# A change to a kernel

A Trainium2 kernel in raw Bass. Each change is traced through the code before it is run; then its result is given, and at the end why.

## The inputs

From the reference program:

~~~python
D_MODEL = 2048
BATCH = 1
SEQ = 512
DEPTH = 1
DEC_BATCH = 8
DEC_SEQ = 8
PAST_LEN = 2048
PAGE_SIZE = 128
HEAD_DIM_A = 64
N_HEADS_A = D_MODEL // 128
N_KV_A = N_HEADS_A // 4
GROUP_A = N_HEADS_A // N_KV_A
WINDOW = 128
ATTN_BLOCK = 128
N_HEADS_R = 8
DK_R = D_MODEL // (4 * N_HEADS_R)
DV_R = 2 * DK_R
RET_CHUNK = 128
PEER_HEADS = 8
N_KEYS = 128
N_EXPERTS = N_KEYS * N_KEYS
PEER_TOPK = 16
D_KEY = 256
D_KEY_HALF = D_KEY // 2
PEER_BLOCK = 128
PLE_DIM = 256
ROPE_THETA = 10000.0
EPS = 1e-6
NEG_INF = -1e30
IN_SIZES = (N_HEADS_A * HEAD_DIM_A, N_KV_A * HEAD_DIM_A, N_KV_A * HEAD_DIM_A,
            N_HEADS_R * DK_R, N_HEADS_R * DK_R, N_HEADS_R * DV_R, N_HEADS_R * DV_R,
            D_MODEL, D_MODEL)
IN_COLS = sum(IN_SIZES)
kernel_name = "hybrid_swa_retention_peer_step"
_drawn_inputs = setup_inputs
def setup_inputs(seed: int = 0) -> dict:
    key = jax.random.key(seed)
    ks = jax.random.split(key, 24)
    f = jnp.float32
    nrm = lambda k, shape, s=1.0: jax.random.normal(k, shape, f) * s
    gain = lambda k, shape: 1.0 + 0.02 * jax.random.normal(k, shape, f)
    return {
        "x_prompt": nrm(ks[0], (BATCH, SEQ, D_MODEL)),
        "x_sample": nrm(ks[1], (DEC_BATCH, DEC_SEQ, D_MODEL)),
        "cache_k_win": nrm(ks[2], (DEPTH, DEC_BATCH, WINDOW, N_KV_A, HEAD_DIM_A)),
        "cache_v_win": nrm(ks[3], (DEPTH, DEC_BATCH, WINDOW, N_KV_A, HEAD_DIM_A)),
        "state_ret": nrm(ks[4], (DEPTH, DEC_BATCH, N_HEADS_R, DK_R, DV_R)),
        "p_prompt": nrm(ks[5], (DEPTH, BATCH, SEQ, PLE_DIM)),
        "p_sample": nrm(ks[6], (DEPTH, DEC_BATCH, DEC_SEQ, PLE_DIM)),
        "ln1": gain(ks[7], (DEPTH, D_MODEL)),
        "w_in": nrm(ks[8], (DEPTH, D_MODEL, IN_COLS), D_MODEL ** -0.5),
        "attn_sinks": nrm(ks[9], (DEPTH, N_HEADS_A), 0.5),
        "ln_ret": gain(ks[10], (DEPTH, N_HEADS_R * DV_R)),
        "w_branch_attn": nrm(ks[11], (DEPTH, N_HEADS_A * HEAD_DIM_A, D_MODEL), (N_HEADS_A * HEAD_DIM_A) ** -0.5),
        "w_branch_ret": nrm(ks[12], (DEPTH, N_HEADS_R * DV_R, D_MODEL), (N_HEADS_R * DV_R) ** -0.5),
        "w_out": nrm(ks[13], (DEPTH, D_MODEL, D_MODEL), D_MODEL ** -0.5),
        "ln2": gain(ks[14], (DEPTH, D_MODEL)),
        "w_peer_query": nrm(ks[15], (DEPTH, D_MODEL, PEER_HEADS * D_KEY), D_MODEL ** -0.5),
        "peer_sub_keys": nrm(ks[16], (DEPTH, 2, N_KEYS, D_KEY_HALF), D_KEY_HALF ** -0.5),
        "peer_u": nrm(ks[17], (DEPTH, N_EXPERTS, D_MODEL), D_MODEL ** -0.5),
        "peer_v": nrm(ks[18], (DEPTH, N_EXPERTS, D_MODEL), PEER_HEADS ** -0.5),
        "ln_ple": gain(ks[19], (DEPTH, D_MODEL)),
        "w_ple_gate": nrm(ks[20], (DEPTH, D_MODEL, D_MODEL), D_MODEL ** -0.5),
        "w_ple_proj": nrm(ks[21], (DEPTH, PLE_DIM, D_MODEL), PLE_DIM ** -0.5),
        "ln_final": gain(ks[22], (D_MODEL,)),
    }
def setup_inputs(seed=0):
    import zlib
    import numpy as np
    out = dict(_drawn_inputs(seed))
    spreads = {}
    factors = {'attn_sinks': 31.979, 'ln_ret': 11.412, 'ln_ple': 200.0, 'ln_final': 22.543, 'ln2': 9.599}
    for name, (base, spread) in spreads.items():
        noise = np.random.default_rng([zlib.crc32(name.encode()), seed]).standard_normal(out[name].shape)
        drawn = base * np.exp(spread * noise) if base else spread * noise
        out[name] = __import__('jax').numpy.asarray(drawn.astype(out[name].dtype))
    for name, factor in factors.items():
        out[name] = (out[name] * factor).astype(out[name].dtype)
    return out
~~~

## The kernel

This version passes the check below. Parts that the changes do not touch are left out, as marked.

~~~python
from contextlib import ExitStack, contextmanager
import numpy as np
import concourse.bass as bass
from concourse import mybir
F32 = mybir.dt.float32
F32R = mybir.dt.float32r
U32 = mybir.dt.uint32
ALU = mybir.AluOpType
ACT = mybir.ActivationFunctionType
AX = mybir.AxisListType
P = 128
D = 2048
KD = D // P
NP_TOK, NB_S, NS_S = 512, 8, 8
T = NP_TOK + NB_S * NS_S
# ... lines 16 to 20 left out
PH, NK, TOPK = 8, 128, 16
# ... lines 22 to 24 left out
N_FEAT = 28
# ... lines 26 to 31 left out
B_BR = B_IN + (N_FEAT + N_SPILL) * 2
B_O = B_BR + KD * 2
B_Q = B_O + KD * 2
B_U = B_Q + KD * 2
NCHUNK = NK
GRP = 4
NG = NCHUNK // GRP
GT = 32
# ... lines 40 to 46 stand in the diff
UG = 4 * ND
B_PG = B_U + 2 * NCHUNK
N_BLOCKS = B_PG + 36
W_V = B_U + 2 * NCHUNK
NV = 8 * NG
SKIP = NV
A_IN, A_BR = 0, N_FEAT
# ... lines 54 to 67 left out
        self.eng, self.sem, self.n, self.loops = eng, sem, 0, []
    def did(self, ins):
        ins.then_inc(self.sem, 1)
        self.n += 1
    def wait(self, back=0):
        v = self.n - back
        for reg, per in self.loops:
            v = reg * per + v
        self.eng.wait_ge(self.sem, v)
# ... lines 77 to 85 left out
def at_step(base, loops, scale=1):
    v = base
    for reg, per in loops:
        v = reg * (per * scale) + v
    return v
def halves(ap):
    return ap.rearrange("p (a b) -> p a b", a=2)
def build(nc, d, o):
    ctx = ExitStack()
    with ctx:
        base = (nc.sbuf_base + 63) // 64 * 64
        limit = base + nc.sbuf_bytes_remaining - 64
        def at(name, shape, dt, offset):
            size = 4
            for s in shape[1:]:
                size *= s
            assert offset % 4 == 0 and base + offset + size <= limit, (name, offset, size, limit - base)
            return nc.alloc_sbuf_tensor_at(name, shape, dt, offset=base + offset)
        def run(start, *items):
            out = []
            for name, shape, dt in items:
                out.append(at(name, shape, dt, start))
                size = 4
                for s in shape[1:]:
                    size *= s
                start += (size + 31) // 32 * 32
            return out, start
        TB = T * 4
        (raw, whi, wlo), e = run(0, ("w_raw", [P, 2, 8, P], F32), ("w_hi", [P, 2, 8, P], F32R),
                                 ("w_lo", [P, 2, 8, P], F32R))
        (ones, ident, swap, iota, lns, ln_ret, sink_q, nsink_q, sink_r, nsink_r, sub_k, cdec, rms_m, rstd), e = run(
            e, ("ones", [P, P], F32), ("ident", [P, P], F32), ("swap", [P, P], F32), ("iota", [P, P], F32),
            ("lns", [P, 4, KD], F32), ("ln_ret_c", [P, HR], F32), ("sink_q", [P, 8, 2], F32),
            ("nsink_q", [P, 8, 2], F32), ("sink_r", [P, 1], F32), ("nsink_r", [P, 1], F32),
            ("sub_k", [P, 2, NK], F32), ("cdec", [P, 2, 4], F32), ("rms_m", [P, T], F32), ("rstd", [P, T], F32))
# ... lines 121 to 123 left out
        rM = rA + KD * TB
        rH = rA + 38 * TB
        rZ = rH + 32 * TB
# ... lines 127 to 129 left out
        (sq, hf), _ = run(rZ, ("sq", [P, 2, T], F32), ("hf", [P, 4, T], F32))
# ... lines 131 to 140 left out
        (spill, stg), _ = run(rA + 34 * TB, ("spill", [P, 2, T], F32), ("stg", [P, 2, T], F32))
        (att, s_prompt, mkd), _ = run(
            rA + 36 * TB, ("att", [P, 2, 2, P], F32), ("s_prompt", [P, 4, P], F32), ("mkd", [P, HR, NB_S], F32))
# ... lines 144 to 147 left out
        (cross, intra, qs), _ = run(rZ, ("cross", [P, 4, 192], F32), ("intra", [P, HR, P], F32),
                                    ("qs", [P, NB_S, 2, 4 * NS_S], F32))
# ... lines 150 to 156 left out
        (ck, cv, mask_c), _ = run(rR, ("ck", [P, 2, 2, P], F32), ("cv", [P, 2, 256], F32), ("mask_c", [P, P], F32))
        s0 = [at(f"s0_{t}", [P, NB_S, P], F32, offset) for t, offset in enumerate((rK, rS, rS + 4096, rR))]
        (gn_sq, head_h), _ = run(rZ, ("gn_sq", [P, 2, T], F32), ("head_h", [P, HR, HR], F32))
        gn_g = [at(f"gn_g{u}", [P, 2, T], F32, offset) for u, offset in enumerate((rK, rS))]
        gn_var, gn_root = rms_m, rstd
        (oa_hi, or_hi), e = run(rT, ("oa_hi", [P, 8, T], F32R), ("or_hi", [P, 8, T], F32R))
        assert e <= rA + 34 * TB
        oa_lo = at("oa_lo", [P, 8, T], F32R, rA)
        or_lo = at("or_lo", [P, 8, T], F32R, rA + 10 * TB)
        g_ab = at("g_ab", [P, 2, 2, T], F32, rA + 34 * TB)
        (br_t,), _ = run(rZ, ("br_t", [P, 3, T], F32))
        (qf, work, tv, ti, wv, wi, comb, hot, bv, bi, bab, bf, gij, gmx), e = run(
            rM, ("qf", [P, 2, T], F32), ("work", [P, TT, NK], F32), ("tv", [P, TT, 16, TOPK], F32),
            ("ti", [P, TT, 16, TOPK], F32), ("wv", [P, TT, TOPK], F32), ("wi", [P, TT, TOPK], U32),
# ... lines 171 to 179 stand in the diff
            ("oh_i", [P, 2, 4, P], F32))
        g_st = at("g_st", [P, 2, NK, GT], F32, rM)
        (a_hi, a_lo, g_in), e = run(rM, ("a_hi", [P, 2, GRP, TD], F32R), ("a_lo", [P, 2, GRP, TD], F32R),
                                    ("g_in", [P, 2, ND, GRP, GT], F32))
# ... lines 184 to 196 stand in the diff
        (p_hi, p_lo, proj, sg), _ = run(rM, ("p_hi", [P, 2, T], F32R), ("p_lo", [P, 2, T], F32R),
                                        ("proj", [P, KD, T], F32), ("sg", [P, 2, T], F32))
        p_raw = at("p_raw", [P, 2, T], F32, rZ + 4 * TB)
        PS = ctx.enter_context(nc.psum_tensor("PS", [P, 8, 512], F32))
# ... lines 201 to 204 left out
        names = """raw0 raw1 hi lo used free_a free_b vt const ones x0 x1 x2 x3 x_again s0 s0_out gn0 gn1 gab0 gab1 gin0 gin1
            p p_done spill0 spill1 gput0 gput1 out win_out kv_out sp_out chain passed passed_pe passed_act
            sq sqm ms rt hf hhi h_done rot rotf rope tr_k tr_v trf_k trf_v
            as_mm as_m as_e as_p as_t as_tc as_o as_of bs_mm bs_m bs_e bs_p bs_t bs_tc bs_o bs_of
            rt_mm rt_at rt_qx rt_o rt_of rt_sf ro_c st_mm st_at st_kb st_o st_of st_s st_sf
# ... lines 210 to 216 stand in the diff
        s_hi, s_lo, s_used, s_free_a, s_free_b = S["hi"], S["lo"], S["used"], S["free_a"], S["free_b"]
        block = ctx.enter_context(nc.Block())
        @block.sync
        def _(sp):
            def loads(b0, b1, skip=0):
                with sp.Fori(0, (b1 - b0) // 2) as i:
                    for u in range(2):
                        sp.wait_ge(s_lo, i * 2 + (b0 + u - 1))
                        sp.dma_start(raw[:, u].rearrange("p m c -> p (m c)"), d["w"][i * 2 + (b0 + u + skip)]
                                     ).then_inc(s_raw[u], 16)
            def value_load(b, loops=()):
                bl = [(r, 8 * n) for r, n in loops]
                sp.dma_start(v_slot(b)[0].rearrange("p m c -> p (m c)"), d["w"][at_step(W_V + b, bl)]
                             ).then_inc(S[f"v_raw{b % 4}"], 16)
            def gated_inputs(g, u, loops=()):
                sp.dma_start(gl[:, u], d["asp"][bass.ds(at_step(GRP * g, [(r, GRP * n) for r, n in loops]), GRP), :, 0:TD]
                             .rearrange("c p t -> p c t")).then_inc(S[f"gl{u}"], 16)
                sp.dma_start(g_in[:, u].rearrange("p b i t -> p b (i t)"),
                             d["g_scr"][0:ND, :, bass.ds(at_step(GRP * g, [(r, GRP * n) for r, n in loops]), GRP)]
                             .rearrange("b j i t -> j b (i t)")).then_inc(S[f"gin{u}"], 16)
            for u in range(2):
                sp.dma_start(raw[:, u].rearrange("p m c -> p (m c)"), d["w"][u]).then_inc(s_raw[u], 16)
# ... lines 239 to 245 stand in the diff
            loads(B_PG - 16, B_PG)
            for b in range(2):
                sp.wait_ge(s_lo, B_PG + b - 1)
                value_load(b)
            sp.wait_ge(s_used, B_PG)
            for b in range(2, 4):
                value_load(b)
            for u in range(2):
                sp.wait_ge(S[f"asp{u}"], 16 * (PRE // 2))
            def values(g, loops=(), more=True):
                bl = [(r, 8 * n) for r, n in loops]
                for j in range(8):
                    if more and j == 0:
# ... lines 259 to 275 stand in the diff
                sp.wait_ge(S["h_done"], 3 * KD + 2 * n + 2)
                sp.dma_start(o["y"][:, 2 * n:2 * n + 2], x[:, 2 * n:2 * n + 2]).then_inc(S["out"], 16)
            sp.wait_ge(S["out"], 16 * (KD // 2))
            sp.wait_ge(S["win_out"], 32)
            sp.wait_ge(S["kv_out"], 32)
            sp.wait_ge(S["sp_out"], 16)
            for u in range(2):
                sp.wait_ge(S[f"spill{u}"], 16 * (N_SPILL // 2))
                sp.wait_ge(S["s0_out"], 64)
        @block.gpsimd
        def _(pool):
# ... lines 287 to 290 left out
            for dst, name in ((lns, "lns"), (ident, "ident"), (swap, "swap"), (iota, "iota"), (ln_ret, "ln_ret"), (sink_q, "sink_q"), (sink_r, "sink_r"), (sub_k, "sub_k"),
                              (cdec, "cdec")):
                pool.dma_start(dst[:], d[name]).then_inc(const, 16)
            pool.dma_start(o["kc"], d["cache_k"][:, NS_S:]).then_inc(out, 16)
            pool.dma_start(o["vc"], d["cache_v"][:, NS_S:]).then_inc(out, 16)
            for dst, name in ((mask_p, "mask_p"), (kdec, "kdec")):
                pool.dma_start(dst[:], d[name]).then_inc(S["tabf"], 16)
            pool.wait_ge(S["h_done"], KD)
            for dst, name in ((cos_t, "cos"), (sin_t, "sin")):
                pool.dma_start(dst[:], d[name]).then_inc(S["tabr"], 16)
# ... lines 301 to 317 left out
            for dst, name in ((cross, "cross"), (intra, "intra")):
                pool.dma_start(dst[:], d[name]).then_inc(S["tabn"], 16)
            pool.wait_ge(S["tr_v"], len(VALUES))
            for dst, name in ((mask_n, "mask_n"), (mkd, "mkd")):
                pool.dma_start(dst[:], d[name]).then_inc(S["smalls"], 16)
# ... lines 323 to 398 left out
            def put(t, loops=(), per=1, more=True):
                bl, tl = [(r, 4 * per) for r in loops], [(r, 2 * per) for r in loops]
                if more:
                    split(B_U + 2 * t + 2, bl)
                    split(B_U + 2 * t + 3, bl)
                pool.wait_ge(s_free_b, at_step(N_SPILL + t + 1, tl))
                pool.dma_start(d["asp"][at_step(t, tl)], gsp[:, t % 2]).then_inc(S[f"asp{t % 2}"], 16)
            pool.wait_ge(s_lo, B_U + 2)
            def puts(t0, n):
                with pool.Fori(0, n // 2) as i:
                    for u in range(2):
                        put(t0 + u, [i])
            puts(0, UA)
            with pool.Fori(0, ND // 2) as i:
                for u in range(2):
                    for c in range(4):
# ... lines 415 to 445 stand in the diff
        def _(act):
            def split(b, loops=()):
                act.wait_ge(s_raw[b % 2], at_step(16 * (b // 2 + 1), loops, 8))
                if b >= 2:
# ... lines 450 to 473 left out
            def relay(n, j):
                for m in range(2):
                    act.dma_start(v_block[n, j, m], w_value[n, j, m]).then_inc(S["relaid"], 16)
# ... lines 477 to 479 left out
            def values_turned(i):
                act.wait_ge(S["tr_v"], i + 1)
                b0 = 4 if i < len(VALUES) - 1 else 2
                dst = v_tok[:, :, i * P:(i + 1) * P] if i < 2 else vr_tok[:, :, i - 2]
                nc.scalar.activation(dst[:, 0:4], PS[:, b0, :].rearrange("p (t c) -> p t c", t=4), ACT.Copy
                                     ).then_inc(S["trf_v"], 1)
                nc.scalar.activation(dst[0:64, 4], PS[0:64, b0 + 1, 0:P], ACT.Copy).then_inc(S["trf_v"], 1)
# ... lines 487 to 619 left out
            def plain(t, loops=()):
                bl = [(r, 4) for r in loops]
                split(B_U + 2 * t + 2, bl)
                split(B_U + 2 * t + 3, bl)
# ... lines 624 to 626 left out
            with act.Fori(0, UA // 2 - 2) as i:
# ... lines 628 to 631 left out
                nc.scalar.activation(bv[0:ROWS[tt], tt], bv[0:ROWS[tt], tt], ACT.Exp).then_inc(S["ft_e"], 1)
            plain(UA - 2)
            plain(UA - 1)
            act.sem_inc(S["g_ev"], 2)
            def beside(s, c, loops=()):
# ... lines 637 to 643 stand in the diff
                    nc.scalar.activation(g_st[:, s % 2, :, 4 * n:4 * n + 4],
                                         PS[:, n % 2, :].rearrange("p (t i) -> p i t", t=4), ACT.Copy
                                         ).then_inc(S["g_ev"], 1)
                    split(B_U + 2 * t + 2 + half, bl)
                gelu_out(t, [(r, 4) for r in loops])
            for s in range(2):
                for c in range(4):
                    beside(s, c)
                    relay(N_FEAT + (4 * s + c) // 2, 6 + c % 2)
            with act.Fori(0, ND // 2 - 1) as i:
                for s in range(2):
# ... lines 655 to 661 stand in the diff
            def high(c, loops=(), group=False):
                if group:
                    act.wait_ge(S["v_used"], at_step(8 * (c // GRP - 1), [(r, 8 * n) for r, n in loops]))
                act.wait_ge(S["gat"], at_step(c + 1, [(r, GRP * n) for r, n in loops]))
                nc.scalar.activation(a_hi[:, c // GRP % 2, c % GRP], af[:, c % 2], ACT.Copy).then_inc(S["ahi"], 1)
            def value_high(b, loops=()):
                bl = [(r, 8 * n) for r, n in loops]
                act.wait_ge(S[f"v_raw{b % 4}"], at_step(16 * (b // 4 + 1), [(r, 2 * n) for r, n in loops], 16))
                if b >= 4:
                    act.wait_ge(S["v_used"], at_step(b - 3, bl))
                elif b < 2:
                    act.wait_ge(s_used, B_PG - 1 + b)
                nc.scalar.activation(v_slot(b)[1], v_slot(b)[0], ACT.Copy).then_inc(S["v_hi"], 1)
            with act.Fori(0, (NCHUNK - 4 - UA - UG - len(late)) // 2) as i:
# ... lines 676 to 687 left out
            def values(g, loops=(), more=True):
                for j in range(8):
                    if more or j < 5:
                        value_high(8 * g + j + 3, loops)
                    if more and j in (0, 2, 4, 5):
                        high(GRP * (g + 1) + (j + 1) // 2, loops, g > 0 and j == 0)
            values(0)
            with act.Fori(0, (NG - 2) // 2) as i:
                for g in range(2):
                    values(1 + g, [(i, 2)])
            values(NG - 1, more=False)
            for u in range(2):
                act.wait_ge(s_raw[u], 16 * (B_PG // 2 + 1))
                act.wait_ge(S["v_used"], NV - 3 + u)
# ... lines 702 to 708 stand in the diff
                    split(B_PG + 6 + 2 * u, [(i, 4)])
                    split(B_PG + 7 + 2 * u, [(i, 4)])
                    act.wait_ge(S["pas"], i * 2 + (u + 1))
                    nc.scalar.activation(halves(sg[:, u]), ring_b(u), ACT.Sigmoid).then_inc(s_free_b, 1)
# ... lines 713 to 722 left out
        def _(dve):
# ... lines 724 to 742 left out
            def norm(r, split_too):
# ... lines 744 to 769 left out
                else:
                    with dve.Fori(0, KD // 2) as i:
                        for u in range(2):
                            v.scalar_tensor_tensor(x[:, i * 2 + u], x[:, i * 2 + u], lns[:, r, bass.ds(i * 2 + u, 1)],
                                                   rstd[:], ALU.mult, ALU.mult).then_inc(S["h_done"], 1)
# ... lines 775 to 782 left out
            def turned(f):
                r = ROPE.index(f)
                s = DKR ** -0.5 if f >= KR else 1.0
                dst = feat[:, kept(f)]
# ... lines 787 to 792 left out
                v.tensor_tensor(dst, rot_c[:], rot_s[:], ALU.add).then_inc(S["rope"], 1)
# ... lines 794 to 802 left out
            def evicted(f):
                dve.wait_ge(s_used, 2 * f + 2)
                if f in VALUES:
# ... lines 806 to 810 left out
                    dst = stg[:, i % 2]
                else:
                    dst = feat[:, kept(f)]
                v.tensor_copy(halves(dst), ring_a(f)).then_inc(s_free_a, 1)
# ... lines 815 to 838 left out
            def a_prob(n):
# ... lines 840 to 846 left out
                v.tensor_tensor(sm[:, q, :, 0:w], sm[:, q, :, 0:w], den[:, q, 2:4].unsqueeze(2).broadcast_to([P, 2, w]),
                                ALU.mult).then_inc(S["as_p"], 1)
# ... lines 849 to 892 left out
            def state(n):
# ... lines 894 to 896 left out
                else:
                    dve.wait_ge(S["rt_o"], n + 1)
                    v.scalar_tensor_tensor(s_prompt[:, t], s_prompt[:, t], cdec[:, 0, t:t + 1], PS[:, 0, 256:256 + P],
                                           ALU.mult, ALU.add).then_inc(S["rt_sf"], 1)
                    dve.wait_ge(S["ro_c"], n + 1)
                    dst = o_r[:, 2 * t:2 * t + 2, c * P:(c + 1) * P]
                    v.tensor_tensor(dst, dst, PS[:, 2:4, P:2 * P], ALU.add).then_inc(S["rt_of"], 1)
            def retained_s(t):
# ... lines 905 to 911 left out
                v.tensor_tensor(att[0:64, t % 2, :, 0:64], PS[0:64, 0:2, 0:64], intra_s[0:64, 2 * t:2 * t + 2],
                                ALU.mult).then_inc(S["st_at"], 1)
# ... lines 914 to 920 left out
            def state_s(t):
                dve.wait_ge(S["ro_c"], 16 + t + 1)
                dst = o_r[:, 2 * t:2 * t + 2, NP_TOK:T]
                v.tensor_tensor(dst, dst, PS[:, 2:4, P:P + 64], ALU.add).then_inc(S["st_of"], 1)
                for q in range(2):
                    dve.wait_ge(S["st_s"], 2 * t + q + 1)
                    st = s0[t][:, 4 * q:4 * q + 4]
                    v.scalar_tensor_tensor(st, st, cdec[:, 1, t:t + 1],
                                           PS[:, q, :].rearrange("p (b v) -> p b v", b=4),
                                           ALU.mult, ALU.add).then_inc(S["st_sf"], 1)
            def heads():
                dve.wait_ge(S["sp_out"], 16)
                dve.wait_ge(S["st_o"], 4)
                for h in range(HR):
                    v.tensor_scalar(head_h[:, h], iota[:, 0:HR], float(h), None, ALU.is_equal).then_inc(S["gn_h"], 1)
                v.tensor_copy(pick_h[:], ident[0:HR, 0:HR].unsqueeze(2).broadcast_to([HR, HR, P])
                              ).then_inc(S["gn_h"], 1)
            def centred(h):
                dve.wait_ge(S["gn_mu"], h + 1)
                v.scalar_tensor_tensor(halves(o_r[:, h]), PS[:, 0:2, 0:TH], -1.0 / DVR, halves(o_r[:, h]),
                                       ALU.mult, ALU.add).then_inc(S["gn_dd"], 1)
            def roots():
# ... lines 943 to 954 left out
                v.scalar_tensor_tensor(root, var, 1.5, root, ALU.add, ALU.mult).then_inc(S["gn_rs"], 1)
            def scaled(p):
# ... lines 957 to 963 left out
                for h in pair:
                    ch.wait(back=1 - h % 2)
                    v.tensor_tensor(o_r[:, h], o_r[:, h], gn_g[p % 2][:, h % 2], ALU.mult).then_inc(S["gn_x"], 1)
# ... lines 967 to 1030 left out
            with dve.Fori(0, KD // 2) as i:
                for u in range(2):
                    split(B_O + 2 * u + 2, [(i, 4)])
                    split(B_O + 2 * u + 3, [(i, 4)])
                    xt = halves(x[:, i * 2 + u])
                    v.tensor_tensor(xt, xt, ring_a(u), ALU.add).then_inc(s_free_a, 1)
            dve.wait_ge(s_free_a, A_Q)
            norm(1, True)
            def query(t, loops=()):
                bl = [(r, 4) for r in loops]
# ... lines 1041 to 1080 left out
            for tt in range(TT):
# ... lines 1082 to 1105 left out
                v.tensor_tensor(bv[0:n, tt], bv[0:n, tt], gmx[0:n, tt].unsqueeze(2).broadcast_to([n, PH, TOPK]),
                                ALU.subtract).then_inc(S["ft_x"], 1)
# ... lines 1108 to 1111 left out
                for s in range(2):
# ... lines 1113 to 1120 left out
                    ch.did(v.tensor_reduce(gij[0:n, tt, 1 + s], hot[0:n], AX.X, ALU.add))
            for tt, n in enumerate(ROWS):
                dve.wait_ge(S["ft_e"], tt + 1)
                ch.did(v.tensor_reduce(gmx[0:n, tt], bv[0:n, tt], AX.X, ALU.add))
# ... lines 1125 to 1128 left out
            for tt, n in enumerate(ROWS):
                v.tensor_tensor(gij[0:n, tt, 0].rearrange("p (h k) -> p h k", h=PH), bv[0:n, tt],
                                gmx[0:n, tt].unsqueeze(2).broadcast_to([n, PH, TOPK]), ALU.mult
                                ).then_inc(S["ft_g"], 1)
            for tt, n in enumerate(ROWS):
                dve.wait_ge(S["tr_g"], tt + 1)
                v.tensor_copy(gij_t[:, tt * P:tt * P + n], PS[:, tt % 4, 0:384].rearrange("p (c t) -> p t c", c=3)[:, 0:n]
# ... lines 1136 to 1172 stand in the diff
                cl = [(r, GRP * n) for r, n in loops]
                if k == 0:
                    g = c // GRP
                    dve.wait_ge(S[f"gl{par}"], at_step(16 * (g // 2 + 1), loops, 8))
                    dve.wait_ge(S[f"gin{par}"], at_step(16 * (g // 2 + 1), loops, 8))
                if c >= 2:
                    dve.wait_ge(S["a_rdy"], at_step(c - 1, cl))
                v.tensor_tensor(af[:, c % 2].rearrange("p (b t) -> p b t", b=ND),
                                gl[:, par, k].rearrange("p (b t) -> p b t", b=ND), g_in[:, par, :, k], ALU.mult
                                ).then_inc(S["gat"], 1)
            def low(c, loops=()):
                par, k = c // GRP % 2, c % GRP
                dve.wait_ge(S["ahi"], at_step(c + 1, [(r, GRP * n) for r, n in loops]))
                v.tensor_tensor(a_lo[:, par, k], af[:, c % 2], a_hi[:, par, k].bitcast(F32), ALU.subtract
                                ).then_inc(S["a_rdy"], 1)
            def value_low(b, loops=()):
# ... lines 1189 to 1244 stand in the diff
            for k in range(2):
                hi_lo(p_raw[:, k], p_hi[:, k], p_lo[:, k]).then_inc(S["p_done"], 1)
            for q in range(4):
                for m in range(4):
                    if m < 3:
                        dve.wait_ge(S["vt"], NV + 3 * q + m + 1)
# ... lines 1251 to 1257 left out
            def ple(t, loops=(), more=True):
                bl, tl = [(r, 4) for r in loops], [(r, 2) for r in loops]
# ... lines 1260 to 1266 left out
                v.tensor_tensor(x[:, n], x[:, n], proj[:, n], ALU.add).then_inc(S["pas"], 1)
# ... lines 1268 to 1275 left out
        def _(pe):
            mm = nc.tensor.matmul
# ... lines 1278 to 1335 left out
            def keys_over(j):
                pe.wait_ge(S["rope"], ROPE.index(KR + j) + 1)
# ... lines 1338 to 1372 left out
            def a_scores(n):
# ... lines 1374 to 1376 left out
                else:
                    pe.wait_ge(s_free_a, N_FEAT)
                    pe.wait_ge(S["rope"], len(ROPE))
                k0 = max(c - 1, 0) * P
# ... lines 1381 to 1411 left out
            def b_scores(b):
# ... lines 1413 to 1417 left out
                for kv in range(KVA):
# ... lines 1419 to 1421 left out
                    rows = slice(32 * kv, 32 * kv + 32)
# ... lines 1423 to 1425 left out
            def b_turn(b):
# ... lines 1427 to 1432 left out
                pe.transpose(PS[0:64, 2, P:2 * P], sm[:, b % 2, 0, P:P + 64], ident[:]).then_inc(S["bs_t"], 1)
            def b_values(b):
# ... lines 1435 to 1440 left out
                for kv in range(KVA):
                    p, u = kv // 2, kv % 2
                    dst = PS[64 * u:64 * u + 64, 3, 32 * p:32 * p + 32]
# ... lines 1444 to 1545 left out
            for s in range(N_SLOT):
# ... lines 1547 to 1587 left out
                tile(ring_b(t), None, (s % 2, 0, 8), h_hi, h_lo, range(8 * (s % 2) + 4, 8 * (s % 2) + 8), False,
                     s % 2 == 1, at=4).then_inc(s_used, 1)
# ... lines 1590 to 1643 left out
            pe.sem_inc(S["g_mm"], 2)
            with pe.Fori(0, UG // 2) as i:
                for c in range(2):
                    t = UA + c
                    pe.wait_ge(s_free_b, i * 2 + (N_SPILL + t - 1))
                    for s in range(2):
                        pe.wait_ge(s_lo, i * 4 + (B_U + 2 * t + s + 1))
                        for k in range(8):
                            ins = tile(ring_b(t), None, (s, 0, 8), h_hi, h_lo, [8 * s + k], s + k == 0, s * k == 7,
                                       at=k)
# ... lines 1654 to 1658 left out
                            pe.wait_ge(S["oh"], i * 4 + (n + 1))
                            pe.wait_ge(S["g_ev"], i * 4 + (n + 1))
                            for q in range(4):
                                ins = mm(PS[:, n % 2, q * P:(q + 1) * P], oh_j[:, n % 2, q], oh_i[:, n % 2, q],
                                         start=True, stop=True)
                            ins.then_inc(S["g_mm"], 1)
            with pe.Fori(0, (NCHUNK - UA - UG) // 2) as i:
                for u in range(2):
                    plain(UA + UG + u, [i])
            pe.wait_ge(S["g_ev"], 8 * ND + 2)
            def values(g, loops=()):
                bl, tl = [(r, 8 * n) for r, n in loops], [(r, KD * n) for r, n in loops]
# ... lines 1671 to 1677 stand in the diff
                    for m in range(2):
                        f = 2 * j + m
                        if g or f >= 8:
                            pe.wait_ge(S["v_free"], at_step(KD * g + f - 7, tl))
                        elif f == 4:
                            pe.wait_ge(s_free_b, N_SPILL + NCHUNK)
                        for k in range(GRP):
                            for r, (w, xx) in enumerate(((wh, a_hi), (wh, a_lo), (wl, a_hi))):
                                ins = mm(PS[:, f % 8, 0:TD], w[:, m, k], xx[:, par, k],
                                         start=k + r == 0, stop=k == GRP - 1 and r == 2)
                        ins.then_inc(S["v_used" if m else "vt"], 1)
            values(0)
            with pe.Fori(0, (NG - 2) // 2) as i:
# ... lines 1691 to 1704 stand in the diff
                for m in range(4):
# ... lines 1706 to 1712 stand in the diff
def _tables():
    f = np.float32
    t = {}
    t["ones"] = np.ones((P, P), f)
    t["ident"] = np.eye(P, dtype=f)
# ... lines 1718 to 1724 left out
    t["iota"] = np.tile(np.arange(P, dtype=f), (P, 1))
    inv = (10000.0 ** (-np.arange(0, DA, 2) / DA)).astype(f)
    pos = np.concatenate([np.arange(NP_TOK), PAST + np.tile(np.arange(NS_S), NB_S)]).astype(f)
# ... lines 1728 to 1758 left out
def kernel(**inputs):
# ... lines 1760 to 1803 left out
    d["g_scr"] = nc.dram_tensor("gate_scr", (NGT, P, NK, GT), F32, kind="Internal").ap()
# ... lines 1805 to 1817 left out
~~~

## The check

Each version is built for the chip and then run in the instruction-level simulator with its race detector on. The run must end, and the outputs must be finite and agree with the reference within bounds. A version can fail by a data race, a semaphore race, a deadlock, NaN or inf, wrong values, a read of memory that it has not written, or a refusal by the build. The simulator fills memory that was never written with NaN and refuses most reads of bytes that still belong to an earlier tile.

## Change 1, to the kernel above

~~~diff
--- before.py
+++ after.py
@@ -40,7 +40,10 @@
 NGT = T // GT
 NPRE = NG
 PRE = NPRE * GRP
-TG = 128
+TX = 32
+TG = P + TX
+GR_X = 5
+NK_G = GR_X * TX
 TD = T - TG
 ND = TD // GT
 UA = 24
@@ -171,9 +174,11 @@
             ("comb", [P, PH, 256], F32), ("hot", [P, P, TOPK], F32), ("bv", [P, TT, PH, TOPK], F32), ("bi", [P, P], U32),
             ("bab", [P, 2, P], U32), ("bf", [P, 2, P], F32), ("gij", [P, TT, 3, P], F32),
             ("gmx", [P, TT, PH], F32))
-        (row_i, act_i, g_sel, f_sel, tok, part), e = run(
-            e, ("row_i", [P, P], U32), ("act_i", [P, P], U32), ("g_sel", [P, P], F32), ("f_sel", [P, P], F32),
-            ("tok", [P, 1], F32), ("part", [P, 1], F32))
+        assert e <= rH - 2144
+        rT_I = rH - 2144
+        (row_i, act_i, g_sel, sel_x, tok, tok_x, part), e = run(
+            rT_I, ("row_i", [P, TX, GR_X], U32), ("act_i", [P, TX, GR_X], U32), ("g_sel", [P, TX, GR_X], F32), ("sel_x", [P, TX], F32),
+            ("tok", [P, 1], F32), ("tok_x", [P, 1], F32), ("part", [P, 1], F32))
         assert e <= rH
         (gij_t, oh_cur, oh_j, oh_i), _ = run(
             rZ, ("gij_t", [P, T, 3], F32), ("oh_cur", [P, 2, GT, 3], F32), ("oh_j", [P, 2, 4, P], F32),
@@ -184,13 +189,20 @@
         (gl, af), _ = run(rZ, ("gl", [P, 2, GRP, TD], F32), ("af", [P, 2, TD], F32))
         (raw2, whi2, wlo2, rows, acc), e = run(
             rH, ("v_raw", [P, 2, 8, P], F32), ("v_hi", [P, 2, 8, P], F32R), ("v_lo", [P, 2, 8, P], F32R),
-            ("rows", [P, 4, D], F32), ("acc", [P, D], F32))
-        (a_el, a_sel), e = run(e, ("a_el", [P, P], F32), ("a_sel", [P, P], F32))
+            ("rows", [P, GR_X, D], F32), ("acc", [P, D], F32))
         assert e <= rZ
+        rE = rZ + (2 * GRP + 2) * TD * 4
+        (a_el, a_sel), _ = run(rE, ("a_el", [P, NK_G], F32), ("a_sel", [P, NK_G], F32))
+        (f_one, f_sel), _ = run(rE, ("f_one", [P, P], F32), ("f_sel", [P, TX, GR_X], F32))
+        acc_x = at("acc_x", [P, D], F32, rM + 3 * 2 * GRP * TD * 4)
+        assert rM + 3 * 2 * GRP * TD * 4 + D * 4 <= rT_I
         v_rows = nc.dram_tensor("v_rows", (NK * NK, D), F32, kind="Internal").ap()
         v_block = v_rows.rearrange("(n k p) (j m c) -> n j m p k c", k=GRP, p=P, j=8, m=2)
         w_value = d["w"][W_V:W_V + NV].rearrange("(n j) p (m k c) -> n j m p k c", j=8, m=2, k=GRP)
         act_flat = d["asp"].rearrange("c p (t o) -> (c p t) o", o=1)
+        def lowered(b):
+            q = b % 4
+            return ("v_lop", b // 4 + 1, 2) if q == 2 else ("v_lo", 3 * (b // 4) + min(q, 2) + 1, 6)
         def v_slot(b):
             q = b % 4
             return (raw[:, q], whi[:, q], wlo[:, q]) if q < 2 else (raw2[:, q - 2], whi2[:, q - 2], wlo2[:, q - 2])
@@ -210,7 +222,7 @@
             gn_h gn_mu gn_dd gn_q gn_v gn_vv gn_rt gn_rs gn_b gn_s gn_x gn_hi gn_done gsig
             tabf tabr tabn smalls ck0 ck1 cv0 cv1
             oah oab m_done sc_mm sc_f ft_x ft_e ft_g tr_g trf_g oh g_mm g_ev gat ahi a_rdy pas asp0 asp1 gl0 gl1
-            v_raw0 v_raw1 v_raw2 v_raw3 v_hi v_lo v_used v_free relaid index el row0 row1 row2 row3
+            v_raw0 v_raw1 v_raw2 v_raw3 v_hi v_lo v_lop v_used v_free relaid index el0 el1 row0 row1 row2 row3 row4
             a_sel axpy gx_t gx""".split()
         S = {n: ctx.enter_context(nc.semaphore("s_" + n)) for n in names}
         s_raw = [S["raw0"], S["raw1"]]
@@ -239,7 +251,7 @@
             loads(2, B_PG - 16)
             sp.wait_ge(S["g_ev"], 8 * ND + 2)
             for u in range(2):
-                sp.wait_ge(S[f"gput{u}"], 16 * (ND // 2))
+                sp.wait_ge(S[f"gput{u}"], 16 * ((ND + 1 - u) // 2))
                 sp.wait_ge(S[f"asp{u}"], 16 * 4)
             for g in range(2):
                 gated_inputs(g, g)
@@ -259,17 +271,19 @@
                         sp.wait_ge(S["gat"], at_step(GRP * (g + 1), [(r, GRP * n) for r, n in loops]))
                         gated_inputs(g + 2, g % 2, loops)
                     b = 8 * g + j + 4
-                    sp.wait_ge(S["v_lo"], at_step(b - 3, bl))
+                    name, n, per = lowered(b - 4)
+                    sp.wait_ge(S[name], at_step(n, [(r, per * c) for r, c in loops]))
                     value_load(b, loops)
             with sp.Fori(0, (NG - 2) // 2) as i:
                 for g in range(2):
                     values(g, [(i, 2)])
             values(NG - 2, more=False)
             for b in range(NV - 4, NV):
-                sp.wait_ge(S["v_lo"], b - 3)
+                name, n, _ = lowered(b - 4)
+                sp.wait_ge(S[name], n)
                 value_load(b)
             for u in range(2):
-                sp.wait_ge(S["v_lo"], NV - 3 + u)
+                sp.wait_ge(S["v_lo"], lowered(NV - 4 + u)[1])
                 sp.dma_start(raw[:, u].rearrange("p m c -> p (m c)"), d["w"][B_PG + SKIP + u]).then_inc(s_raw[u], 16)
             loads(B_PG + 2, N_BLOCKS, SKIP)
             for n in range(KD // 2):
@@ -415,31 +429,50 @@
                         put(UA + 4 * u + c, [i], 4)
                     pool.wait_ge(S["g_ev"], i * 16 + (8 * u + 10))
                     pool.dma_start(d["g_scr"][i * 2 + u], g_st[:, u]).then_inc(S[f"gput{u}"], 16)
+            for c in range(4):
+                put(UA + UG - 4 + c)
+            pool.wait_ge(S["g_ev"], 8 * ND + 2)
+            pool.dma_start(d["g_scr"][ND - 1], g_st[:, 0]).then_inc(S["gput0"], 16)
             puts(UA + UG, NCHUNK - 2 - UA - UG)
             put(NCHUNK - 2)
             put(NCHUNK - 1, more=False)
-            def pick(k0, n):
-                for k in range(k0, k0 + n):
-                    pool.indirect_dma_start(a_el[:, k:k + 1], None, act_flat,
-                                            bass.IndirectOffsetOnAxis(ap=act_i[:, k:k + 1], axis=0)
-                                            ).then_inc(S["el"], 16)
-            def row(k):
-                if k >= 4:
-                    pool.wait_ge(S["axpy"], k - 2)
-                pool.indirect_dma_start(rows[:, k % 4], None, v_rows,
-                                        bass.IndirectOffsetOnAxis(ap=row_i[:, k:k + 1], axis=0)
-                                        ).then_inc(S[f"row{k % 4}"], 16)
+            def pick(n):
+                pool.indirect_dma_start(a_el[:, n:n + 1], None, act_flat,
+                                        bass.IndirectOffsetOnAxis(ap=act_i[:, n // GR_X, n % GR_X].unsqueeze(1), axis=0)
+                                        ).then_inc(S[f"el{n // GR_X % 2}"], 16)
+            def row(n):
+                if n >= GR_X:
+                    pool.wait_ge(S["axpy"], n - GR_X + 3)
+                pool.indirect_dma_start(rows[:, n % GR_X], None, v_rows,
+                                        bass.IndirectOffsetOnAxis(ap=row_i[:, n // GR_X, n % GR_X].unsqueeze(1), axis=0)
+                                        ).then_inc(S[f"row{n % GR_X}"], 16)
+            def value_low(b):
+                pool.wait_ge(S["v_hi"], b + 1)
+                q = v_slot(b)
+                nc.gpsimd.tensor_tensor(q[2], q[0], q[1].bitcast(F32), ALU.subtract).then_inc(S["v_lop"], 1)
             pool.wait_ge(S["index"], 1)
             for u in range(2):
                 pool.wait_ge(S[f"asp{u}"], 16 * (PRE // 2))
             pool.wait_ge(s_used, B_PG)
+            pool.wait_ge(S["v_hi"], 3)
+            value_low(2)
             nc.gpsimd.memset(acc[:], 0.0).then_inc(S["axpy"], 1)
-            pick(0, 8)
+            nc.gpsimd.memset(acc_x[:], 0.0).then_inc(S["axpy"], 1)
+            for n in range(2 * GR_X):
+                pick(n)
             pool.wait_ge(S["relaid"], 32 * NV)
-            for k in range(P):
-                row(k)
-                if k % 8 >= 4 and k < P - 8:
-                    pick(8 * (k // 8 + 1) + 2 * (k % 4), 2)
+            for n in range(GR_X):
+                row(n)
+            for g in range(NG):
+                for i in range(GR_X):
+                    if g < NG - 1:
+                        row(GR_X * (g + 1) + i)
+                    if g < NG - 2:
+                        pick(GR_X * (g + 2) + i)
+                    if i == 1:
+                        value_low(8 * g + 6)
+                    if i == 3 and g < NG - 1:
+                        value_low(8 * g + 10)
             pool.wait_ge(S["gat"], NCHUNK)
             pool.dma_start(p_raw[:], d["pT"]).then_inc(S["p"], 16)
         @block.scalar
@@ -637,7 +670,7 @@
                 t = UA + 4 * s + c
                 bl, ul = [(r, 16) for r in loops], [(r, 16) for r in loops]
                 if s >= 2 and c == 0:
-                    act.wait_ge(S[f"gput{s % 2}"], at_step(16, [(r, 1) for r in loops], 16))
+                    act.wait_ge(S[f"gput{s % 2}"], at_step(16 * (s // 2), [(r, 1) for r in loops], 16))
                 for half in range(2):
                     n = 2 * c + half
                     act.wait_ge(S["g_mm"], at_step(8 * s + n + 3, ul))
@@ -655,7 +688,10 @@
                     for c in range(4):
                         beside(2 + s, c, [i])
                         relay(i * 4 + (2 * s + c // 2), 6 + c % 2)
-            late = [(n, j) for n in range(4 * (ND // 2 - 1), N_FEAT) for j in (6, 7)]
+            for c in range(4):
+                beside(ND - 1, c)
+                relay(4 * (ND // 2 - 1) + c // 2, 6 + c % 2)
+            late = [(n, j) for n in range(4 * (ND // 2 - 1) + 2, N_FEAT) for j in (6, 7)]
             for c, (n, j) in enumerate(late):
                 plain(UA + UG + c)
                 relay(n, j)
@@ -702,7 +738,7 @@
                 nc.scalar.activation(whi[:, u], raw[:, u], ACT.Copy).then_inc(s_hi, 1)
             weights(B_PG + 2, 2)
             act.wait_ge(S["v_free"], 2 * NV)
-            act.wait_ge(S["gx"], 8)
+            act.wait_ge(S["gx"], 9)
             norm(2)
             with act.Fori(0, KD // 2 - 1) as i:
                 for u in range(2):
@@ -1136,37 +1172,52 @@
                               ).then_inc(S["trf_g"], 1)
             dve.wait_ge(S["trf_g"], TT)
             fix = ((slice(0, 64), 4, NP_TOK), (slice(64, P), 3, NP_TOK - P))
-            ch.did(v.tensor_tensor(f_sel[:], iota[:], ident[:], ALU.mult))
+            quarters = [slice(TX * q, TX * q + TX) for q in range(4)]
+            src_x = slice(TD % P, TD % P + TX)
+            four = lambda ap: ap.rearrange("p (a b) -> p a b", b=4)
+            ch.did(v.tensor_tensor(f_one[:], iota[:], ident[:], ALU.mult))
+            ch.did(v.tensor_reduce(sel_x[:], ident[:].rearrange("p (e t) -> p t e", e=4), AX.X, ALU.add))
             for r, tt, first in fix:
-                ch.did(v.tensor_copy(g_sel[r], gij[r, tt, 0]))
+                ch.did(v.tensor_copy(g_sel[r, :, 0:4], four(gij[r, tt, 0])))
+            for r in quarters:
+                ch.did(v.tensor_copy(g_sel[r, :, 4], gij[src_x, TD // P, 0, r]))
             ch.wait()
-            ch.did(v.tensor_reduce(part[:], f_sel[:], AX.X, ALU.add))
+            ch.did(v.tensor_reduce(part[:], f_one[:], AX.X, ALU.add))
             ch.wait()
             for r, tt, first in fix:
                 ch.did(v.tensor_scalar(tok[r], part[r], float(first), None, ALU.add))
-                ch.did(v.scalar_tensor_tensor(f_sel[r], gij[r, tt, 1], float(NK), gij[r, tt, 2], ALU.mult, ALU.add))
+                ch.did(v.scalar_tensor_tensor(f_sel[r, :, 0:4], four(gij[r, tt, 1]), float(NK), four(gij[r, tt, 2]),
+                                              ALU.mult, ALU.add))
+            for r in quarters:
+                ch.did(v.tensor_scalar(tok_x[r], part[r], float(TD - r.start), None, ALU.add))
+                ch.did(v.scalar_tensor_tensor(f_sel[r, :, 4], gij[src_x, TD // P, 1, r], float(NK),
+                                              gij[src_x, TD // P, 2, r], ALU.mult, ALU.add))
             ch.wait()
             ch.did(v.tensor_copy(row_i[:], f_sel[:]))
             ch.wait()
-            ch.did(v.tensor_scalar(f_sel[:], f_sel[:], float(T), tok[:], ALU.mult, ALU.add))
+            ch.did(v.tensor_scalar(f_sel[:, :, 0:4], f_sel[:, :, 0:4], float(T), tok[:], ALU.mult, ALU.add))
+            ch.did(v.tensor_scalar(f_sel[:, :, 4], f_sel[:, :, 4], float(T), tok_x[:], ALU.mult, ALU.add))
             ch.wait()
             v.tensor_copy(act_i[:], f_sel[:]).then_inc(S["index"], 1)
+            def one_hots(u, i):
+                ch.wait()
+                ch.did(v.tensor_copy(oh_cur[:, u], gij_t[:, bass.ds(i * (2 * GT) + GT * u, GT)]))
+                ch.wait()
+                for n in range(8):
+                    dve.wait_ge(S["g_mm"], i * 16 + (8 * u + n + 1))
+                    for k in range(4):
+                        cur = oh_cur[:, u, 4 * n + k]
+                        ch.did(v.tensor_scalar(oh_j[:, n % 2, k], iota[:], cur[:, 2:3], None, ALU.is_equal))
+                        last = v.tensor_scalar(oh_i[:, n % 2, k], iota[:], cur[:, 1:2], cur[:, 0:1],
+                                               ALU.is_equal, ALU.mult)
+                        if k < 3:
+                            ch.did(last)
+                        else:
+                            last.then_inc(S["oh"], 1)
             with ch.loop(ND // 2, 2 * (1 + 8 * 7)) as i:
                 for u in range(2):
-                    ch.wait()
-                    ch.did(v.tensor_copy(oh_cur[:, u], gij_t[:, bass.ds(i * (2 * GT) + GT * u, GT)]))
-                    ch.wait()
-                    for n in range(8):
-                        dve.wait_ge(S["g_mm"], i * 16 + (8 * u + n + 1))
-                        for k in range(4):
-                            cur = oh_cur[:, u, 4 * n + k]
-                            ch.did(v.tensor_scalar(oh_j[:, n % 2, k], iota[:], cur[:, 2:3], None, ALU.is_equal))
-                            last = v.tensor_scalar(oh_i[:, n % 2, k], iota[:], cur[:, 1:2], cur[:, 0:1],
-                                                   ALU.is_equal, ALU.mult)
-                            if k < 3:
-                                ch.did(last)
-                            else:
-                                last.then_inc(S["oh"], 1)
+                    one_hots(u, i)
+            one_hots(0, ND // 2)
             dve.wait_ge(S["oh"], TD // 4)
             def product(c, loops=()):
                 par, k = c // GRP % 2, c % GRP
@@ -1189,56 +1240,65 @@
                 dve.wait_ge(S["v_hi"], at_step(b + 1, [(r, 8 * n) for r, n in loops]))
                 q = v_slot(b)
                 v.tensor_tensor(q[2], q[0], q[1].bitcast(F32), ALU.subtract).then_inc(S["v_lo"], 1)
-            def picked(q, loops=()):
-                dve.wait_ge(S["el"], at_step(16 * 8 * (q + 1), [(r, 1) for r in loops], 16 * 8))
-                c = bass.ds(at_step(8 * q, [(r, 8) for r in loops]), 8)
-                v.tensor_tensor(a_sel[:, c], a_el[:, c], g_sel[:, c], ALU.mult).then_inc(S["a_sel"], 1)
-                dve.wait_ge(S["a_sel"], at_step(q + 1, [(r, 1) for r in loops]))
-            def axpy(k, loops=()):
-                kl = [(r, 8) for r in loops]
-                dve.wait_ge(S[f"row{k % 4}"], at_step(16 * (k // 4 + 1), [(r, 2) for r in loops], 16))
-                n = at_step(k, kl)
-                dve.wait_ge(S["axpy"], at_step(k + 1, kl))
-                v.scalar_tensor_tensor(acc[:], rows[:, k % 4], a_sel[:, bass.ds(n, 1)], acc[:], ALU.mult, ALU.add
-                                       ).then_inc(S["axpy"], 1)
-            def values(g, loops=(), more=True, k0=None):
+            def picked(g, loops=()):
+                dve.wait_ge(S[f"el{g % 2}"], at_step(16 * GR_X * (g // 2 + 1), [(r, n // 2) for r, n in loops], 16 * GR_X))
+                c = bass.ds(at_step(GR_X * g, [(r, GR_X * n) for r, n in loops]), GR_X)
+                s = bass.ds(at_step(g, loops), 1)
+                v.tensor_tensor(a_sel[:, c], a_el[:, c], g_sel[:, s].rearrange("p a b -> p (a b)"), ALU.mult
+                                ).then_inc(S["a_sel"], 1)
+                dve.wait_ge(S["a_sel"], at_step(g + 1, loops))
+            def axpy(g, i, loops=()):
+                dve.wait_ge(S[f"row{i}"], at_step(16 * (g + 1), loops, 16))
+                n = GR_X * g + i
+                kl = [(r, GR_X * c) for r, c in loops]
+                dve.wait_ge(S["axpy"], at_step(n + 2, kl))
+                dst = acc if i < 4 else acc_x
+                v.scalar_tensor_tensor(dst[:], rows[:, i], a_sel[:, bass.ds(at_step(n, kl), 1)], dst[:], ALU.mult,
+                                       ALU.add).then_inc(S["axpy"], 1)
+            def values(g, loops=(), more=True):
                 bl = [(r, 8 * n) for r, n in loops]
                 fl = [(r, KD * n) for r, n in loops]
+                turns = (0, 1, 2, 4, 5) if not more else (3, 4, 5, 6, 7) if g == 0 else (1, 2, 3, 6, 7)
                 if g:
                     dve.wait_ge(S["v_free"], at_step(KD * g, fl))
+                if turns[0] < 3:
+                    picked(g, loops)
                 for j in range(8):
                     for m in range(2):
                         dve.wait_ge(S["v_used" if m else "vt"], at_step(8 * g + j + 1, bl))
                         xt = x[:, 2 * j + m, 0:TD]
                         v.tensor_tensor(xt, xt, PS[:, (2 * j + m) % 8, 0:TD], ALU.add).then_inc(S["v_free"], 1)
-                    if more or j < 5:
+                    if (more or j < 5) and (j + 3) % 4 != 2:
                         value_low(8 * g + j + 3, loops)
                     if more and j in (1, 3, 5, 6):
                         low(GRP * (g + 1) + j // 2, loops)
                     if more and j in (0, 2, 4, 5):
                         product(GRP * (g + 1) + (j + 1) // 2, loops)
-                    if k0 is not None and (j % 2 == 1 or not more):
-                        axpy(k0 + (j // 2 if more else j), [r for r, n in loops])
+                    if j == 3 == turns[0]:
+                        picked(g, loops)
+                    if j in turns:
+                        axpy(g, turns.index(j), loops)
             for c in range(GRP):
                 product(c)
                 low(c)
-            for b in range(3):
+            for b in range(2):
                 value_low(b)
             values(0)
             with dve.Fori(0, (NG - 2) // 2) as i:
-                picked(0, [i])
                 for g in range(2):
-                    values(1 + g, [(i, 2)], k0=4 * g)
-            picked(P // 8 - 1)
-            values(NG - 1, more=False, k0=P - 8)
+                    values(1 + g, [(i, 2)])
+            values(NG - 1, more=False)
             dve.wait_ge(S["v_free"], 2 * NV)
             for q in range(4):
                 dve.wait_ge(S["gx_t"], q + 1)
                 src = PS[:, 4 + q, :].rearrange("p (f t) -> p f t", f=4)
-                for c, t0 in ((slice(64, P), TD), (slice(0, 64), NP_TOK)):
+                for c, t0 in ((slice(64, P), NP_TOK - 64), (slice(0, 64), NP_TOK)):
                     xt = x[:, 4 * q:4 * q + 4, t0:t0 + 64]
                     v.tensor_tensor(xt, xt, src[:, :, c], ALU.add).then_inc(S["gx"], 1)
-            dve.wait_ge(S["gx"], 8)
+            dve.wait_ge(S["gx_t"], 5)
+            xt = x[:, :, TD:TD + TX]
+            v.tensor_tensor(xt, xt, PS[:, 0, :].rearrange("p (f t) -> p f t", f=KD), ALU.add).then_inc(S["gx"], 1)
+            dve.wait_ge(S["gx"], 9)
             for u in range(2):
                 split(B_PG + u)
             dve.wait_ge(S["p"], 16)
@@ -1671,7 +1731,8 @@
                 par = g % 2
                 pe.wait_ge(S["a_rdy"], at_step(GRP * (g + 1), [(r, GRP * n) for r, n in loops]))
                 for j in range(8):
-                    pe.wait_ge(S["v_lo"], at_step(8 * g + j + 1, bl))
+                    name, n, per = lowered(8 * g + j)
+                    pe.wait_ge(S[name], at_step(n, [(r, per * c) for r, c in loops]))
                     _, wh, wl = v_slot(j)
                     wh = wh.rearrange("p (m k) c -> p m k c", k=GRP)
                     wl = wl.rearrange("p (m k) c -> p m k c", k=GRP)
@@ -1691,14 +1752,17 @@
                 for g in range(2):
                     values(1 + g, [(i, 2)])
             values(NG - 1)
-            pe.wait_ge(S["axpy"], P + 1)
+            pe.wait_ge(S["axpy"], NK_G + 2)
             pe.wait_ge(S["v_free"], 2 * NV)
             for q in range(4):
                 for f in range(4):
                     ins = pe.transpose(PS[:, 4 + q, f * P:(f + 1) * P], acc[:, (4 * q + f) * P:(4 * q + f + 1) * P],
                                        ident[:])
                 ins.then_inc(S["gx_t"], 1)
-            pe.wait_ge(S["v_free"], 2 * NV)
+            for f in range(KD):
+                ins = mm(PS[:, 0, f * TX:(f + 1) * TX], acc_x[:, f * P:(f + 1) * P], sel_x[:], start=True, stop=True)
+            ins.then_inc(S["gx_t"], 1)
+            pe.wait_ge(S["gx"], 9)
             pe.wait_ge(S["p_done"], 2)
             for q in range(4):
                 pe.wait_ge(s_lo, B_PG + q + 1)
@@ -1706,7 +1770,6 @@
                     pe.wait_ge(s_free_a, A_PG + 4 * q + m - 1)
                     tile(ring_a(m), None, (q % 2, m, 2), p_hi, p_lo, range(2), True, True
                          ).then_inc(S["vt"] if m < 3 else s_used, 1)
-            pe.wait_ge(S["gx"], 8)
             norm(2)
             project(ring_b, s_free_b, N_SPILL + NCHUNK, 2 * KD, B_PG + 4, KD)
             norm(3)
~~~

### Trace

**Step 1. Inventory, in diff order.**
- Constants: TG 128→160, TD 448→416, ND 14→13, UG 56→52. New: TX=32, GR_X=5, NK_G=160.
- Index buffers move to rH-2144. `f_sel`, `a_el` and `a_sel` move to rE, where `f_one` is new. `rows` gets 5 slots. `acc_x` and `lowered` are new.
- Semaphores: `v_lop`, `el0`, `el1` and `row4` are new.
- SP: `gput` totals, and `v_lo` waits become `lowered`.
- Pool: an odd tail for the 13th gate block, regrouped pick/row, and value_low for b%4==2.
- ACT: gput target, 13th beside, `late`, and gx 9.
- DVE: index building, `one_hots` tail, picked/axpy/values, and a bank 0 add.
- PE: lowered waits, axpy 162, the `sel_x` matmul into bank 0, and gx 9.

**Step 2. Space.** TB=2304, so rM to rH is 50688 bytes. The routing run sums to 4608+2560+5120+5120+320+320+8192+8192+2560+512+1024+1024+7680+160 = 47392. The limit is 48544, so the first assert holds. The index run is 640·3+128+32·3 = 2144 and ends exactly at rH. a_hi, a_lo and g_in take 3·13312 = 39936; `acc_x` ends at 48128, below 48544. In rH: 24576+40960+8192 = 73728 = 32·TB, which equals rZ, so `e <= rZ` holds. rE = rZ+16640, and a_el plus a_sel end at 17920, where the old gl/af ended (14336+3584).

**Step 3. Lifetimes of the moved buffers.** Does `f_one`/`f_sel` at rZ+16640 hit oh_i? gij_t, oh_cur, oh_j and oh_i end at 15872, so no. a_el reuses f_sel bytes; picks follow `pool.wait_ge(S["index"], 1)`, and index follows the last f_sel read. acc_x covers gij (39552–47232). Its memset also follows index, and DVE waited for `trf_g` TT before building the indices, so the PE reads are over. g_st ends at 32768. proj (9216–46080) and sg (to 50688) cover acc_x and sel_x, but DVE and ACT wait for gx 9, which follows gx_t 5. Whether an unprinted small tensor sits in 49504–50688 cannot be seen.

**Step 4. p_raw against af.** p_raw is 9216–13824 in rZ. gl now ends at 13312, so p_raw newly overlaps af[:,0], last read by high(126) and low(126). The wait `S["gat"], NCHUNK` names product(127), which DVE issues after low(126). Pool's last `value_low(254)` also waits for v_hi 255. ACT's value_high(254) waited for v_used 251, inside PE group 31, which began with a_rdy 128. Thus low(126), and the ACT read before it, are finished. Closed.

**Step 5. Odd gate block.** The Fori runs 6 trips, covering blocks 0–11. ACT `beside(12, c)` waits for gput0 16·6 = 96; Pool's six even puts give 96. Its g_mm waits are 99..106; PE gives 2+26·4 = 106. DVE `one_hots(0, 6)` copies columns 384–415. Its waits are 97+n, and for n=7 that is 104, matching matmul 101 finished for the two-slot ring. oh totals 104 = TD//4. Pool puts t=72..75, waits for g_ev 106 and stores g_scr[12]. gput0=112 and gput1=96, as SP asks. ch.loop's 2·57 equals the body. Its exit accounting is left out.

**Step 6. Relays and parity.** Pairs j=6,7: the prologue gives n=28–31, the loop (5 trips) 0–19, the 13th block 20–21, late 22–27. All 32 occur. len(late)=12; 128-4-24-52-12 = 36, even. PE's plain loop has 52/2 trips and puts(76, 50) has 25.

**Step 7. lowered counts.** DVE lowers 0,1,3,4,5,7,…; b=3 needs 3, b=4 needs 4, b=7 needs 6: right. Pool lowers 2,6,10,14; b=10 needs 3: right. Per group of eight the counts are 6 and 2. In values, DVE skips j=3 and j=7; Pool covers 8g+6 and 8g+10, the last being 250 then 254. SP's tail for B_PG uses lowered(252) and lowered(253), both v_lo. Overwriting wlo2[0] with b=10 follows v_hi 11, whose ACT copy waited for v_used 7, so PE had finished b=6.

**Step 8. Is there a cycle through Pool?** At g=0, value_low(6) comes after row(6), which waits for axpy 4, i.e. axpys 0 and 1 at DVE j=3,4. Those need PE only to j=4; PE wants b=6 at j=6. value_low(10) follows row(8), which needs axpy count 6, reached at DVE j=6. PE wants b=10 at group 1, j=2, and ACT copies it in group 0, j=7. Middle group g: row(5g+6) needs axpy(g,1), at DVE j=2, before PE's j=6; row(5g+8) needs axpy(g,3), at j=6, before the next j=2. In group 31 there are no rows, so 254 depends only on v_hi. Picks for g are issued in Pool group g-2, before DVE's picked(g) needs them. No cycle.

**Step 9. Shared DMA semaphores.** Could picks of g+2 fill picked(g)'s count on the same el? pick(5(g+2)) follows row(5(g+1)), which waits for axpy 5g+3, i.e. axpy(g,0), after picked(g). No. Loop form: g=1 gives 80+80i and g=2 gives 160+80i, both right. Row slot n%5: waiting for n-2 equals 2 memsets plus axpys 0..n-5, so WAR is covered, and each row semaphore has one row in flight. The last count is 162, as PE waits.

**Step 10. Values.** Tokens 448–511 are on partitions 64–127 and 512–575 on 0–63. Tokens 416–447 come from gij[32:64, 3], and quarter q takes picks 32q..32q+31. tok_x = p+416-32q is right. The largest index, 16383·576+575, is below 2^24. `four` and the fifth column keep weight, row and activation in the same place. sel_x[p,t]=1 where p%32=t, so acc_x.T @ sel_x sums the four quarters into [128,32] per feature tile. 16·32 = 512 columns fill bank 0.

**Step 11. Operand and bank rules.** The f_sel column operation has both SBUF inputs starting at partition 32, one quadrant, so the Trainium skill's VectorE hang rule on two inputs (VectorE: DVE Perf Modes) does not apply. The Pool subtraction and memset touch SBUF only. The bank 0 matmuls come after v_free 2·NV, while DVE reads banks 4–7: no shared bank. Each is a single start/stop group in its own columns, so clearing bits in the bank loses nothing. PE reuses banks only after gx 9, and DVE does not wait for PE between gx_t 5 and gx 9.

**Step 12. Weighing.** No fault was found. The riskiest new access is the p_raw load over af[:,0], closed by `pool.wait_ge(S["v_hi"], b + 1)` in value_low(254). What remains unseen is ch.loop's exit and the unprinted allocations. The forecast is a pass.

Verdict before the run: it passes the check (chance of passing: 82 in 100).

### Result

The version passed the check. It also gave the right result on a Trainium2 chip.

## Why change 1 passed

A near version failed with a semaphore race:

~~~text
SemaphoreRace: DVE (I-7971) waits for semaphore $235 s_el >= 80, which can be met by Pool (I-1082) (incremented it to 16), Pool (I-1085) (incremented it to 32), Pool (I-1088) (incremented it to 48), Pool (I-1091) (incremented it to 64), Pool (I-1094) (incremented it to 80) and also by Pool (I-1097) (incremented it to 96), Pool (I-1100) (incremented it to 112), Pool (I-1103) (incremented it to 128), Pool (I-1106) (incremented it to 144), Pool (I-1109) (incremented it to 160): on hardware the wait may pass after either.
~~~

From that version to this one:

~~~diff
--- before.py
+++ after.py
@@ -223,5 +223,5 @@
             tabf tabr tabn smalls ck0 ck1 cv0 cv1
             oah oab m_done sc_mm sc_f ft_x ft_e ft_g tr_g trf_g oh g_mm g_ev gat ahi a_rdy pas asp0 asp1 gl0 gl1
-            v_raw0 v_raw1 v_raw2 v_raw3 v_hi v_lo v_lop v_used v_free relaid index el row0 row1 row2 row3 row4
+            v_raw0 v_raw1 v_raw2 v_raw3 v_hi v_lo v_lop v_used v_free relaid index el0 el1 row0 row1 row2 row3 row4
             a_sel axpy gx_t gx""".split()
         S = {n: ctx.enter_context(nc.semaphore("s_" + n)) for n in names}
@@ -440,5 +440,5 @@
                 pool.indirect_dma_start(a_el[:, n:n + 1], None, act_flat,
                                         bass.IndirectOffsetOnAxis(ap=act_i[:, n // GR_X, n % GR_X].unsqueeze(1), axis=0)
-                                        ).then_inc(S["el"], 16)
+                                        ).then_inc(S[f"el{n // GR_X % 2}"], 16)
             def row(n):
                 if n >= GR_X:
@@ -1242,5 +1242,5 @@
                 v.tensor_tensor(q[2], q[0], q[1].bitcast(F32), ALU.subtract).then_inc(S["v_lo"], 1)
             def picked(g, loops=()):
-                dve.wait_ge(S["el"], at_step(16 * GR_X * (g + 1), [(r, n) for r, n in loops], 16 * GR_X))
+                dve.wait_ge(S[f"el{g % 2}"], at_step(16 * GR_X * (g // 2 + 1), [(r, n // 2) for r, n in loops], 16 * GR_X))
                 c = bass.ds(at_step(GR_X * g, [(r, GR_X * n) for r, n in loops]), GR_X)
                 s = bass.ds(at_step(g, loops), 1)
~~~

The place most easily broken is the activation gather. Pool runs `for n in range(2 * GR_X): pick(n)` before its row loop, so ten indirect DMAs, for groups 0 and 1, can be in flight together.

The near version counted all ten on `s_el`, and `picked(0)` waited for 80. Its message lists the first five picks (16 to 80) and the next five (96 to 160) as able to meet that wait. The DMA page of the Trainium skill gives the chip rule: DMAs in flight on one semaphore can fill each other's counts, since engines finish independently. Group 1's partial completions could release the read of group 0's `a_el` columns.

Here `S[f"el{n // GR_X % 2}"]` separates neighbouring groups, and `picked` waits on `el{g % 2}` for `16 * GR_X * (g // 2 + 1)`: 80 for groups 0 and 1, 160 for groups 2 and 3. The five picks of one group may share a semaphore because the wait needs all five.

Group g+2 returns to the same semaphore safely. Its first pick follows `row(GR_X * (g + 1) + i)` at i=0, which waits for `axpy` 5g+3: two memsets and 5g+1 updates. The last of those is `axpy(g, 0)`, which DVE runs after `picked(g)` has passed its wait.

The trace in hindsight. The forecast was right. Step 9 decided it: it asked the near version's question one group further on and closed it with the row wait for `axpy` 5g+3. It did not spell out that groups 0 and 1 are in flight together on el0 and el1.

Step 3 is false in "acc_x covers gij (39552–47232)": `acc_x` starts at 39936, so it overlaps 39936–47232. Step 8 is false in "254 depends only on v_hi": Pool must first pass `row(159)`, which waits for `axpy` 157, reached at the end of DVE group 30; no cycle follows.

The exit of `ch.loop` and the unprinted allocations rested on left-out lines. The pass shows no checked fault there, and the chip run separately gave the right result.

To carry over. When a change issues gathers for two groups ahead of the consumer, give groups that can be in flight together separate semaphores, and check that a semaphore's next group is issued only after the consumer has passed its wait for the previous one, or after all the increments which that wait counts.
